# A change to a kernel

A Trainium2 kernel in raw Bass. Each change is traced through the code before it is run; then its result is given, and at the end why.

## The inputs

From the reference program:

~~~python
D_MODEL = 1024
BATCH = 1
SEQ = 2048
DEPTH = 2
DEC_BATCH = 1
DEC_SEQ = 32
PAST_LEN = 512
CHUNK = 64
EPS = 1e-6
H_A = 4
DK_A = 64
DV_A = 128
GATE_RANK_A = 16
GATE_NORM_A = 16.0
W_A = H_A * DV_A
H_B = 8
KVH_B = 2
G_B = H_B // KVH_B
HD_B = 64
W_B = H_B * HD_B
WINDOW = 128
WINDOW_CHUNKS = WINDOW // CHUNK
N_BUCKETS = 32
MAX_DISTANCE = 128
D_INNER_C = 2 * D_MODEL
P_C = 64
H_C = D_INNER_C // P_C
G_C = 4
HPG_C = H_C // G_C
N_C = 128
CONV_W = 4
CONV_DIM = D_INNER_C + 2 * G_C * N_C
N_AB = (DEPTH + 1) // 2
N_CL = DEPTH // 2
SPLIT_AB = (H_A * DK_A, H_A * DK_A, W_A, GATE_RANK_A, W_A, W_B, KVH_B * HD_B, KVH_B * HD_B, W_B)
D_IN_AB = 2 * H_A * DK_A + 2 * W_A + GATE_RANK_A + 2 * W_B + 2 * KVH_B * HD_B
SPLIT_C = (D_INNER_C, CONV_DIM, H_C)
D_IN_C = D_INNER_C + CONV_DIM + H_C
kernel_name = 'hybrid_gla_swa_ssd_stream_step'
F32 = jnp.float32
_drawn_inputs = setup_inputs
def setup_inputs(seed: int = 0) -> dict:
    key = jax.random.key(seed)
    ks = jax.random.split(key, 32)
    def nrm(i, shape, scale):
        return jax.random.normal(ks[i], shape, F32) * scale
    win_rows = min(WINDOW, PAST_LEN)
    dt0 = jnp.exp(jax.random.uniform(ks[20], (N_CL, H_C), F32) * (math.log(0.1) - math.log(0.001)) + math.log(0.001))
    dt_bias = dt0 + jnp.log(-jnp.expm1(-dt0))
    return {
        'x_prompt': nrm(0, (BATCH, SEQ, D_MODEL), 1.0),
        'x_sample': nrm(1, (DEC_BATCH, DEC_SEQ, D_MODEL), 1.0),
        'cache_swa_k': nrm(2, (N_AB, DEC_BATCH, win_rows, KVH_B, HD_B), 1.0),
        'cache_swa_v': nrm(3, (N_AB, DEC_BATCH, win_rows, KVH_B, HD_B), 1.0),
        'state_gla': nrm(4, (N_AB, DEC_BATCH, H_A, DK_A, DV_A), 0.5),
        'state_ssd': nrm(5, (N_CL, DEC_BATCH, H_C, P_C, N_C), 0.5),
        'state_conv': nrm(6, (N_CL, DEC_BATCH, CONV_W - 1, CONV_DIM), 1.0),
        'rms_g': 1.0 + nrm(7, (DEPTH, D_MODEL), 0.02),
        'w_in_ab': nrm(8, (N_AB, D_MODEL, D_IN_AB), D_MODEL ** -0.5),
        'w_gate_up_a': nrm(9, (N_AB, GATE_RANK_A, H_A * DK_A), GATE_RANK_A ** -0.5),
        'b_gate_a': nrm(10, (N_AB, H_A * DK_A), 0.1),
        'g_out_a': 1.0 + nrm(11, (N_AB, DV_A), 0.02),
        'g_q_b': 1.0 + nrm(12, (N_AB, HD_B), 0.02),
        'g_k_b': 1.0 + nrm(13, (N_AB, HD_B), 0.02),
        'sink_b': nrm(14, (N_AB, H_B), 0.5),
        'rel_bias': nrm(15, (N_BUCKETS, H_B), 0.5),
        'w_out_ab': nrm(16, (N_AB, W_A + W_B, D_MODEL), (W_A + W_B) ** -0.5),
        'w_in_c': nrm(17, (N_CL, D_MODEL, D_IN_C), D_MODEL ** -0.5),
        'conv_w_c': nrm(18, (N_CL, CONV_W, CONV_DIM), CONV_W ** -0.5),
        'conv_b_c': nrm(19, (N_CL, CONV_DIM), 0.02),
        'dt_bias_c': dt_bias,
        'a_log_c': jnp.log(jax.random.uniform(ks[21], (N_CL, H_C), F32, 1.0, 16.0)),
        'd_skip_c': 1.0 + nrm(22, (N_CL, H_C), 0.1),
        'g_y_c': 1.0 + nrm(23, (N_CL, D_INNER_C), 0.02),
        'w_out_c': nrm(24, (N_CL, D_INNER_C, D_MODEL), D_INNER_C ** -0.5),
    }
def setup_inputs(seed=0):
    import zlib
    import numpy as np
    out = dict(_drawn_inputs(seed))
    spreads = {}
    factors = {'g_out_a': 4.422, 'g_q_b': 8.0, 'g_k_b': 2.836, 'sink_b': 8.0, 'g_y_c': 4.055}
    for name, (base, spread) in spreads.items():
        noise = np.random.default_rng([zlib.crc32(name.encode()), seed]).standard_normal(out[name].shape)
        drawn = base * np.exp(spread * noise) if base else spread * noise
        out[name] = jnp.asarray(drawn.astype(out[name].dtype))
    for name, factor in factors.items():
        out[name] = (out[name] * factor).astype(out[name].dtype)
    return out
~~~

## The kernel

This version passes the check below. Parts that the changes do not touch are left out, as marked.

~~~python
from contextlib import ExitStack
import numpy as np
import concourse.bass as bass
from concourse import mybir
ALU = mybir.AluOpType
ACT = mybir.ActivationFunctionType
AX = mybir.AxisListType
F32 = mybir.dt.float32
U32 = mybir.dt.uint32
F32R = mybir.dt.float32r
P = 128
DM = 1024
KT = DM // P
SEQ, DEC = 2048, 32
NT = 1 + SEQ // P
EPS = 1e-6
HA, DK, DV, RANK = 4, 64, 128, 16
HB, KVH, HD = 8, 2, 64
NBUCK, WIN = 32, 128
GC, HPG, PC, NC, HC = 4, 8, 64, 128, 32
DI = 2048
# ... lines 22 to 44 left out
V_RMS0, V_RMS1, V_BG, V_GO, V_GQ, V_CB, V_GY = 0, 8, 16, 18, 19, 20, 44
# ... lines 46 to 70 left out
def bc(ap, n):
    a, b = ap.shape
    return ap.unsqueeze(2).to_broadcast([a, b, n])
# ... lines 74 to 77 left out
def c_weights(region):
    raw, r = region
# ... lines 80 to 90 left out
def program(nc, a, o):
    ctx = ExitStack()
    with ctx:
# ... lines 94 to 99 left out
        c["vec"] = sb("vec", [P, V_ROWS])
# ... lines 101 to 107 left out
        c["acol"] = sb("acol", [HC, 1])
# ... lines 109 to 122 left out
        d["yT"] = nc.dram_tensor("yT", [NT, P, DI // P, P], F32).ap()
# ... lines 124 to 142 left out
def setup(nc, a, c, d, w, psum):
    with ExitStack() as ctx:
# ... lines 145 to 158 left out
        def weights(eng, k):
            raw = w["raw_a"][:, k, :]
            eng.dma_start(raw[:, 0:QB], wv[k][:, 0:QB]).then_inc(c["wa_in"][k], 16)
            eng.dma_start(raw[:, QB:A_W], wv[k][:, KB:ZB]).then_inc(c["wa_in"][k], 16)
# ... lines 163 to 193 left out
        def _(dve):
            dve.wait_ge(s["params_in"], 16 * n_in)
            nc.vector.tensor_copy(trep[:, :, :], bc(table[:, :], P)).then_inc(s["table_spread"], 1)
# ... lines 197 to 199 left out
            for k, (dst, n) in enumerate(((c["vec"], V_ROWS), (c["convw"], TAPS * CT), (c["convs"], 3 * CT))):
                dve.wait_ge(s["cols_full"], k + 1)
                nc.vector.tensor_copy(dst[:, :], psum[k][:, 0:n]).then_inc(s["cols_copied"], 1)
            dve.wait_ge(s["cols_copied"], 3)
# ... lines 204 to 211 stand in the diff
        def _(act):
            for dst, src in params[1::2]:
                act.dma_start(dst, src).then_inc(s["params_in"], 16)
# ... lines 215 to 218 left out
            nc.scalar.activation(c["acol"][:, :], alog[:, :], ACT.Exp).then_inc(s["exp_a"], 1)
# ... lines 220 to 222 left out
        def _(pe):
# ... lines 224 to 227 left out
            for k, (src, n) in enumerate(((rows, V_ROWS), (wrows, TAPS * CT), (srows, 3 * CT))):
# ... lines 229 to 235 left out
        self.sample = self.fixed and t == 0
        self.R = DEC if self.sample else P
# ... lines 238 to 251 left out
def layer_gla(nc, a, o, c, d, w, psum):
    with ExitStack() as ctx:
# ... lines 254 to 299 left out
        def _(sp):
            wv = a["w_in_ab"][0].rearrange("(k p) n -> k p n", p=P)
            def next_weights():
                sp.wait_ge(c["skew_out"], 16)
                for k in range(KT):
                    raw = w["raw_b"][:, k, :]
                    sp.dma_start(raw[:, 0:512], wv[k][:, QB:KB]).then_inc(c["wb_in"][k], 16)
                    sp.dma_start(raw[:, 512:DM], wv[k][:, ZB:D_AB]).then_inc(c["wb_in"][k], 16)
# ... lines 308 to 354 left out
        def _(act):
            A = nc.scalar.activation
            cx, cg, co = (Chain(act, y) for y in (s["act_x"], s["act_g"], s["act_o"]))
            def weights_high():
                for k in range(KT):
                    act.wait_ge(w_in[k], 32 if k else 48)
                    A(wh[:, k, :], raw_a[:, k, :], ACT.Copy, scale=c["vec"][:, V_RMS0 + k:V_RMS0 + k + 1]).then_inc(s["w_high"], 1)
            def norm_x(x):
# ... lines 363 to 369 left out
                A(st[0:R, 3:4], st[0:R, 2:3], ACT.Exp, scale=-0.5).then_inc(s["rs_x"], 1)
                act.wait_ge(s["rstd_x"], t + 1)
                A(xn[0:R, :], xin[0:R, :], ACT.Copy, scale=st[0:R, 5:6]).then_inc(s["xn_made"], 1)
            def high(x):
# ... lines 374 to 376 left out
                for i in range(2):
                    act.wait_ge(s["h_full"], 2 * x.t + i + 1)
                    A(hh[x.buf][:, 4 * i:4 * i + 4, 0:x.R], B_H[i][:, :].rearrange("p (k r) -> p k r", k=4)[:, :, 0:x.R],
                      ACT.Copy).then_inc(s["h_high"], 1)
            def queries_keys(x):
                act.wait_ge(s["qk_full"], x.t + 1)
                since(act, s["qkt_full"], x, 1)
                A(qk[0:x.R, :], B_QK[0:x.R, :], ACT.Copy).then_inc(s["qk_copied"], 1)
            def values(x):
# ... lines 386 to 388 left out
                A(vg[x.buf][0:R, 512:512 + A_VG], B_VG[0:R, 0:A_VG], ACT.Copy).then_inc(s["vg_copied"], 1)
# ... lines 390 to 392 left out
                A(vg[x.buf][0:R, 0:512], B_V0[0:R, :], ACT.Copy).then_inc(s["v0_copied"], 1)
            def gate_low(x):
                act.wait_ge(s["glt_full"], x.t + 1)
                A(glow[:, 0:x.R], B_G[0:RANK, 0:x.R], ACT.Copy).then_inc(s["glow_copied"], 1)
            def gate_logs(x):
# ... lines 398 to 405 left out
                A(lsp[:, :, 0:R], lsp[:, :, 0:R], ACT.Ln, bias=1.0).then_inc(s["g_ln"], 1)
            def decays(x):
                t, R = x.t, x.R
                act.wait_ge(s["b_scal"], t + 1)
                since(act, s["att_full"], x, 1)
                since(act, s["kd_full"], x, 1)
                since(act, s["s_new"], x, 1)
                for j in range(2):
                    A(eq[:, j, 0:R], bcum[:, j, 0:R], ACT.Exp, scale=1 / 16.0, bias=bsc[:, 0, j:j + 1])
                    A(ek[:, j, 0:R], bcum[:, j, 0:R], ACT.Exp, scale=-1 / 16.0, bias=bsc[:, 1, j:j + 1])
                    A(ekd[:, j, 0:R], bcum[:, j, 0:R], ACT.Exp, scale=-1 / 16.0, bias=bsc[:, 2, j:j + 1])
                A(ebl[:, :, :], bsc[:, 1:3, :], ACT.Exp).then_inc(s["eb_made"], 1)
            def gate_exp(x):
# ... lines 419 to 421 left out
                A(za[x.buf][0:x.R, :], B_ZA[0:x.R, :], ACT.Tanh, scale=0.5).then_inc(s["za_tanh"], 1)
                act.preload_act_table_set("natural_log_exp_and_others")
            def keys_turned(x):
                act.wait_ge(s["kd_full"], x.t + 1)
                since(act, s["sup_full"], x, 1)
                A(kd[0:x.R, :, :], B_KD[0:x.R, 0:2 * P].rearrange("p (j k) -> p j k", j=2), ACT.Copy).then_inc(s["kd_copied"], 1)
# ... lines 428 to 436 left out
            def norm_o(x):
# ... lines 438 to 440 left out
                A(st[0:R, 20:24], st[0:R, 16:20], ACT.Exp, scale=-0.5).then_inc(s["o_ln"], 1)
            def out_high(x):
                act.wait_ge(s["oat_full"], x.t + 1)
                since(act, s["oa_out"], x, 1, 32)
                A(oh[:, :, 0:x.R], B_OAT[:, :].rearrange("p (k r) -> p k r", k=4)[:, :, 0:x.R], ACT.Copy,
                  scale=c["vec"][:, V_GO:V_GO + 1]).then_inc(s["oat_high"], 1)
# ... lines 447 to 481 left out
        def _(dve):
# ... lines 483 to 488 left out
            def weights_low():
                for k in range(KT):
                    dve.wait_ge(s["w_high"], k + 1)
                    V.scalar_tensor_tensor(wl[:, k, :], raw_a[:, k, :], c["vec"][:, V_RMS0 + k:V_RMS0 + k + 1],
                                           wh[:, k, :].bitcast(F32), ALU.mult, ALU.subtract).then_inc(s["w_low"], 1)
# ... lines 494 to 500 left out
            def low(x):
                for i in range(2):
                    dve.wait_ge(s["h_high"], 2 * x.t + i + 1)
                    V.tensor_tensor(hl[x.buf][:, 4 * i:4 * i + 4, 0:x.R],
                                    B_H[i][:, :].rearrange("p (k r) -> p k r", k=4)[:, :, 0:x.R],
                                    hh[x.buf][:, 4 * i:4 * i + 4, 0:x.R].bitcast(F32), ALU.subtract).then_inc(s["h_low"], 1)
# ... lines 507 to 576 left out
            def out_low(x):
                dve.wait_ge(s["oat_high"], x.t + 1)
                V.scalar_tensor_tensor(ol[:, :, 0:x.R], B_OAT[:, :].rearrange("p (k r) -> p k r", k=4)[:, :, 0:x.R],
                                       c["vec"][:, V_GO:V_GO + 1], oh[:, :, 0:x.R].bitcast(F32),
                                       ALU.mult, ALU.subtract).then_inc(s["oat_low"], 1)
# ... lines 582 to 613 left out
        def _(pe):
            M, T = nc.tensor.matmul, nc.tensor.transpose
            def project(out, x, col, n, full):
                for k in range(KT):
                    if x.sample:
                        pe.wait_ge(s["w_low"], k + 1)
# ... lines 620 to 728 left out
def layer_swa(nc, a, o, c, d, w, psum):
    with ExitStack() as ctx:
        def sb(name, shape, dtype=F32):
            return ctx.enter_context(nc.sbuf_tensor(name, shape, dtype))
        bias = sb("bias", [P, HB, 2 * P])
# ... lines 734 to 737 left out
        raw = w["raw_b"]
# ... lines 739 to 879 left out
                ins = nc.gpsimd.tensor_scalar(wdt[:, k, :], wdt[:, k, :], c["vec"][:, V_RMS1 + k:V_RMS1 + k + 1], None, ALU.mult)
# ... lines 881 to 896 left out
        def _(act):
# ... lines 898 to 962 left out
            def time_step(x):
# ... lines 964 to 969 left out
                A(dtw[:, 1, 0:R], dtw[:, 1, 0:R], ACT.Ln, bias=1.0).then_inc(s["dt_ln"], 1)
            def squares(x):
# ... lines 972 to 980 left out
                A(st[0:R, 44:54], st[0:R, 34:44], ACT.Exp, scale=-0.5).then_inc(s["qb_ln"], 1)
            def window_gate(x):
# ... lines 983 to 985 left out
                A(zb[x.buf][0:x.R, :], B_ZB[0:x.R, :], ACT.Tanh, scale=0.5).then_inc(s["zb_tanh"], 1)
                act.preload_act_table_set("natural_log_exp_and_others")
            def keys_turned(x):
# ... lines 989 to 992 left out
                A(vcur[0:R, :], kvin[0:R, P:2 * P], ACT.Copy).then_inc(s["v_copied"], 1)
# ... lines 994 to 996 left out
                A(kz[HD:P, :, 1, P:P + R], kp[HD:P, :, 0:R], ACT.Copy).then_inc(s["kz_made"], 1)
            def start(x, n):
# ... lines 999 to 1004 left out
                A(kz[HD:P, :, 1, 0:P], B_KT[HD:P, 0:KVH * P].rearrange("p (j r) -> p j r", j=KVH), ACT.Copy).then_inc(s["kcache_kept"], 1)
# ... lines 1006 to 1010 left out
            def step(x, n, m):
                first = x.fixed and x.t == 0
# ... lines 1013 to 1052 left out
        def _(dve):
# ... lines 1054 to 1060 left out
            def weights_low(k):
                dve.wait_ge(s["w_high"], k + 1)
                if k < KT:
                    V.scalar_tensor_tensor(wl[:, k, :], raw[:, k, :], c["vec"][:, V_RMS0 + k:V_RMS0 + k + 1],
                                           wh[:, k, :].bitcast(F32), ALU.mult, ALU.subtract).then_inc(s["w_low"], 1)
                else:
                    V.tensor_tensor(vl[:, k - KT, :], raw[:, k - KT, :], vh[:, k - KT, :].bitcast(F32), ALU.subtract).then_inc(s["w_low"], 1)
            def scores(x):
# ... lines 1069 to 1078 left out
                for b in range(4):
                    dve.wait_ge(s["sc_full"], 4 * t + 2 * (b // 2) + 2)
                    h = 4 * (b // 2) + b % 2
                    V.tensor_tensor(sc[0:R, h:h + 3:2, 0:nk],
                                    B_SC[b][0:R, :].rearrange("p (f k) -> p f k", f=2)[:, :, 0:nk],
                                    bias[0:R, h:h + 3:2, 0:nk], ALU.add).then_inc(s["sc_added"], 1)
# ... lines 1085 to 1089 left out
            def window_sums(x):
# ... lines 1091 to 1097 left out
                V.tensor_tensor(z3, z3, bc(st3[0:R, 24:32], HD), ALU.mult).then_inc(s["zw_made"], 1)
            def weights_turned(x, half):
                R = x.R
                dve.wait_ge(s["pt_full"], 2 * x.t + half + 1)
                if half == 0:
                    since(dve, s["pv_full"], x, 1, 2)
                V.tensor_copy(pT[half][0:R, 1, :, 0:R],
                              B_PT[2 * half + 1][0:R, :].rearrange("p (h r) -> p h r", h=4)[:, :, 0:R]).then_inc(s["pt1_copied"], 1)
# ... lines 1106 to 1110 left out
            def ob_low(x):
                dve.wait_ge(s["ob_high"], x.t + 1)
                V.tensor_tensor(ol[:, 4:8, 0:x.R], og_of(x)[:, :, 0:x.R],
                                oh[:, 4:8, 0:x.R].bitcast(F32), ALU.subtract).then_inc(s["ob_low"], 1)
            def channel_weights_low():
                for k in range(KT):
                    dve.wait_ge(c["x_high"], k + 1)
                    V.scalar_tensor_tensor(xl[:, k, :], xr[:, k, :], c["vec"][:, V_RMS1 + k:V_RMS1 + k + 1],
                                           xh[:, k, :].bitcast(F32), ALU.mult, ALU.subtract).then_inc(c["x_low"], 1)
# ... lines 1120 to 1144 left out
            def x1_low(x):
                t, R = x.t, x.R
                since(dve, s["hT_out"], x, 1, 32)
                for k in range(2):
                    dve.wait_ge(s["h2_high"], 2 * t + k + 1)
                    V.tensor_tensor(h1l[:, 4 * k:4 * k + 4, 0:R], h1T[:, 4 * k:4 * k + 4, 0:R],
                                    h1h[:, 4 * k:4 * k + 4, 0:R].bitcast(F32), ALU.subtract).then_inc(s["h2_half"], 1)
# ... lines 1152 to 1159 left out
                cdt(V.tensor_scalar(dtw[:, 2, 0:R], dtac[:, 0, 0:R], c["acol"][:, 0:1], None, ALU.mult))
# ... lines 1161 to 1175 left out
            def window_in(x):
# ... lines 1177 to 1180 left out
                V.tensor_tensor(qn[0:R, :].rearrange("p (h e) -> p h e", h=HB),
                                B_QB[0:R, :].rearrange("p (h e) -> p h e", h=HB),
                                bc(st3[0:R, 0:8], HD), ALU.mult).then_inc(s["qn_made"], 1)
# ... lines 1184 to 1199 left out
            def queries_turned(x):
                dve.wait_ge(s["qtr_full"], x.t + 1)
                since(dve, s["sc_full"], x, 1, 4)
                V.tensor_scalar(qT[:, :, 0:x.R], B_QT[:, :].rearrange("p (k r) -> p k r", k=4)[:, :, 0:x.R],
                                c["vec"][:, V_GQ:V_GQ + 1], None, ALU.mult).then_inc(s["qT_made"], 1)
# ... lines 1205 to 1214 left out
            def step(x, n, m):
                first = x.fixed and x.t == 0
# ... lines 1217 to 1263 left out
        def _(pe):
            M, T = nc.tensor.matmul, nc.tensor.transpose
            def project(out, x, col, full, lo=0, hi=KT):
                for k in range(lo, hi):
                    if x.sample:
                        pe.wait_ge(s["w_low"], k + 1)
# ... lines 1270 to 1294 left out
            def turn_weights(x, half):
                R = x.R
                pe.wait_ge(s["p_made"], 2 * x.t + half + 1)
# ... lines 1298 to 1303 left out
            def weighted(x, half):
                R = x.R
                pe.wait_ge(s["pt0_copied"], 2 * x.t + half + 1)
                pe.wait_ge(s["pt1_copied"], 2 * x.t + half + 1)
# ... lines 1308 to 1315 left out
            def partial(x, n, lo, hi):
                for k in range(lo, hi):
                    if x.sample:
                        pe.wait_ge(s["w_low"], KT + k + 1)
# ... lines 1320 to 1391 left out
            def step(x, n, m):
                first = x.fixed and x.t == 0
# ... lines 1394 to 1440 left out
def layer_c(nc, a, o, c, d, region, wc, psum):
    with ExitStack() as ctx:
# ... lines 1443 to 1450 left out
        acb = sb("acb", [P, HPG, P])
        dtk = sb("dtk", [P, 2 * HPG])
# ... lines 1453 to 1455 left out
        ed = sb("ed", [P, HPG, P])
        cbm = sb("cbm", [P, P])
# ... lines 1458 to 1464 left out
        yT = sb("yT_t", [P, 4, P])
# ... lines 1466 to 1468 left out
        eac = sb("eac", [P, HPG])
        eal = sb("eal", [P, HPG])
        st = sb("st_c", [P, 8])
# ... lines 1472 to 1478 stand in the diff
        block = ctx.enter_context(nc.Block())
        (B_U, B_Z, B_YT, B_XT, B_CB, B_INTER, B_INTRA, B_SUP, B_STATE) = (
            psum[0:2], psum[2], psum[3], psum[4], psum[5], psum[6], psum[7], psum[4], psum[3])
        SLOT_W = (GW, GW + NC, 0, P, 2 * P, 3 * P)
        slot_ct = lambda g, i: (16 + g, 20 + g, 4 * g, 4 * g + 1, 4 * g + 2, 4 * g + 3)[i]
        class Half:
            def __init__(self, g, v, odd, first, par):
                self.g, self.v, self.first, self.par = g, v, first, par
                self.slots = (3, 4, 5) if odd else (0, 1, 2)
                self.lo = self.slots[0]
                self.c0 = 0 if first else UP - 3
                self.h0 = 0 if first or par else DEC
                self.n = 2 * P + (DEC if first else 0)
        class Unit:
            def __init__(self, g, t, ph):
                self.g, self.t, self.ph, self.u = g, t, ph, NT * g + t
                self.sample = isinstance(t, int) and t == 0
                self.last = isinstance(t, int) and t == NT - 1
                self.R = DEC if self.sample else P
                self.buf = (g + ph) % 2
                self.par = 0 if self.sample or ph in (1, 2) else 1
# ... lines 1500 to 1512 left out
        def done(eng, sem, x, n=1):
            if x is not None:
                eng.wait_ge(sem, n * (x.u + 1))
        def alone(x):
            return x.g + 1 == GC and isinstance(x.t, int) and x.t >= NT - 2
        def earlier(x):
            if x is None or x.sample and x.g == 0:
                return None
            return Unit(x.g - 1, NT - 1, 0) if x.sample else Unit(x.g, x.t - 1, (x.ph + 3) % 4)
# ... lines 1522 to 1534 left out
        def _(sp):
# ... lines 1536 to 1538 left out
                                 src[t].rearrange("p (k r) -> p k r", k=KT)[:, :, 0:R]).then_inc(s[f"h_in{par}"], 16)
            def load_pair(t, par, first):
                if first:
                    load_tile(par, 0, 0, DEC)
# ... lines 1543 to 1550 stand in the diff
            def store(x):
                done(sp, s["yT_made"], x)
                sp.dma_start(d["yT"][x.t][:, 4 * x.g:4 * x.g + 4, 0:x.R], yT[:, :, 0:x.R]).then_inc(s["y_out"], 16)
            def state(g, k, dst):
                sp.wait_ge(s["srow_made"], 2 * g + k + 1)
                sp.dma_start(dst[0, 0, g * HPG:(g + 1) * HPG].rearrange("(q h) p n -> (h p) q n", h=2), srow[:, :, :]).then_inc(s["state_out"], 16)
            def first_state(g):
                if g:
                    sp.wait_ge(s["s0_full"], g)
                sp.dma_start(s0[:, :, :], a["state_ssd"][0, 0, g * HPG:(g + 1) * HPG].rearrange("(q h) p n -> (h p) q n", h=2)).then_inc(s["s0_in"], 16)
            def start(first):
                first_state(0)
                load_pair(1, 0, True)
                load_ac(first, None)
                load_pair(3, 1, False)
            def step(cur, nxt, prv):
                g, t = cur.g, cur.t
                if cur.ph % 2 and not (g + 1 == GC and isinstance(t, int) and t >= NT - 4):
                    done(sp, s["z_full"], nxt)
# ... lines 1570 to 1591 left out
            sp.wait_ge(s["y_out"], 16 * GC * NT)
            sp.wait_ge(s["state_out"], 32 * GC)
        @block.gpsimd
        def _(pool):
# ... lines 1596 to 1598 left out
            def fresh(g, odd):
                for lo, hi, ct in parts(g, odd):
                    copy(ub[:, lo:hi, 0:3], c["convs"][:, :].rearrange("p (j c) -> p c j", j=3)[:, ct:ct + hi - lo, :])
                nc.gpsimd.memset(ub[:, 3 * odd:3 * odd + 3, DEC + 3:UP], 0.0).then_inc(s["tail_set"], 1)
            def turned(v, odd):
                pool.wait_ge(s["conv_made"], v + 1)
                pool.sem_inc(s["pool_step"], 1)
            def carry(odd):
                copy(ub[:, 3 * odd:3 * odd + 3, DEC + 3:UP], ub[:, 3 * odd:3 * odd + 3, UW - 3:UW]).then_inc(s["tail_set"], 1)
            for odd in range(2):
                fresh(0, odd)
            for g in range(GC):
# ... lines 1611 to 1615 left out
                with pool.Fori(2, NT - 3, 2) as t:
                    for odd in range(2):
                        turned(16 * g + t + odd, odd)
                        carry(odd)
                for odd in range(2):
                    turned(16 * g + NT - 3 + odd, odd)
# ... lines 1622 to 1629 left out
        def _(act):
            link = Chain(act, s["act_norm"])
            A = nc.scalar.activation
            rms = lambda k: c["vec"][:, V_RMS1 + k:V_RMS1 + k + 1]
            def gate(x, before):
# ... lines 1635 to 1651 stand in the diff
                act.wait_ge(s["uj_made"], 3 * h.v + 3)
                if x is not None:
                    done(act, s["inter_full"], earlier(earlier(x)))
                for i in h.slots:
                    ct = slot_ct(h.g, i)
                    ins = A(acc[h.par][:, i, h.c0:AW], ub[:, i, h.c0 + 3:UW], ACT.Identity, scale=c["convw"][:, 3 * CT + ct:3 * CT + ct + 1],
                            bias=c["vec"][:, V_CB + ct:V_CB + ct + 1])
# ... lines 1659 to 1667 left out
            def norm(x):
# ... lines 1669 to 1672 left out
                A(st[0:R, 3:4], st[0:R, 2:3], ACT.Exp, scale=-0.5).then_inc(s["y_ln"], 1)
                done(act, s["y_rstd"], x)
                A(yn[0:R, :], yb[0:R, :], ACT.Copy, scale=st[0:R, 5:6]).then_inc(s["yn_made"], 1)
                act.preload_act_table_set("exp_and_others")
            def weights_high(g):
                act.wait_ge(c["wx_in"], 48 * (g + 1))
                act.wait_ge(s["uj_full"], 48 * g)
                for k in range(KT):
                    A(xh[:, k, :], xr[:, k, :], ACT.Copy, scale=rms(k)).then_inc(c["x_high"], 1)
            def gate_weights_high(g):
                for k in range(KT):
                    if k % 4 == 0:
                        act.wait_ge(c[f"wz_in{k // 4}"], 16 * (g + 1))
                    A(zh[:, k, :], zr[:, k, :], ACT.Copy, scale=rms(k)).then_inc(s["zw_high"], 1)
# ... lines 1687 to 1697 stand in the diff
                    first_tap(cur.half, cur)
                if prv is not None:
                    act.preload_act_table_set("natural_log_exp_and_others")
# ... lines 1701 to 1718 stand in the diff
                            weights_high(nxt.g + 1)
                        if nxt.t == NT - 1:
                            gate_weights_high(nxt.g + 1)
            def end(last):
# ... lines 1723 to 1728 stand in the diff
            cv, cy, cw, cn = Chain(dve, s["dve_conv"]), Chain(dve, s["dve_y"]), Chain(dve, s["dve_w"]), Chain(dve, s["dve_norm"])
            V = nc.vector
            heads = lambda ap: ap.rearrange("p (h e) -> p h e", h=HPG)
            rms = lambda k: c["vec"][:, V_RMS1 + k:V_RMS1 + k + 1]
            def first_state(g):
                dve.wait_ge(s["s0_full"], g + 1)
                V.tensor_copy(ST[:, :], B_STATE[:, :]).then_inc(s["st_new"], 1)
            def export(g, k):
                dve.wait_ge(s["exp_full"], 2 * g + k + 1)
# ... lines 1738 to 1750 stand in the diff
                    dve.wait_ge(s["conv0_made"], h.v + 1)
                for tap in which:
                    for i in h.slots:
# ... lines 1754 to 1765 left out
            def heads_sum(x):
                R = x.R
                cy.tile(x.u)
                done(dve, s["intra_full"], x)
# ... lines 1770 to 1777 left out
                cn(V.scalar_tensor_tensor(st[0:R, 4:5], st[0:R, 3:4], -0.5, st[0:R, 3:4], ALU.mult, ALU.mult))
                cn(V.tensor_tensor(st[0:R, 4:5], st[0:R, 4:5], st[0:R, 1:2], ALU.mult))
                V.scalar_tensor_tensor(st[0:R, 5:6], st[0:R, 4:5], 1.5, st[0:R, 3:4], ALU.add, ALU.mult).then_inc(s["y_rstd"], 1)
# ... lines 1781 to 1792 stand in the diff
                V.scalar_tensor_tensor(z, z, 1.0, B_Z[0:x.R, :], ALU.add, ALU.mult).then_inc(s["zs_made"], 1)
# ... lines 1794 to 1799 stand in the diff
                V.tensor_copy(bt[0:R, :], B_CB[0:R, 0:P]).then_inc(s["bt_made"], 1)
                V.tensor_tensor(cbm[0:R, 0:R], B_CB[0:R, P:P + R], c["causal"][0:R, 0:R], ALU.mult).then_inc(s["cbm_made"], 1)
                done(dve, s["e_made"], x)
                done(dve, s["xdt_made"], x)
# ... lines 1804 to 1813 stand in the diff
                done(dve, s["yn_made"], before)
                V.tensor_tensor(heads(yb[0:R, :]), heads(B_INTER[0:R, :]), bc(eac[0:R, :], PC), ALU.mult).then_inc(s["inter_used"], 1)
                dve.wait_ge(s["st_new"], x.st_before)
                cw(V.tensor_tensor(heads(ST[:, :]), heads(ST[:, :]), bc(eal[:, :], PC), ALU.mult))
                done(dve, s["inter_used"], x)
                done(dve, s["xd_made"], x)
                cw(V.tensor_tensor(yb[0:R, :], yb[0:R, :], xd[0:R, :], ALU.add))
                if nxt is not None:
                    gate(nxt)
                done(dve, s["sup_full"], x)
                V.tensor_tensor(ST[:, :], ST[:, :], B_SUP[:, :], ALU.add).then_inc(s["st_new"], 1)
            def weights_low(g):
                for k in range(KT):
                    dve.wait_ge(c["x_high"], KT * g + k + 1)
                    V.scalar_tensor_tensor(xl[:, k, :], xr[:, k, :], rms(k), xh[:, k, :].bitcast(F32), ALU.mult, ALU.subtract).then_inc(c["x_low"], 1)
            def gate_weights_low(g):
                for k in range(KT):
                    dve.wait_ge(s["zw_high"], KT * g + k + 1)
                    V.scalar_tensor_tensor(zl[:, k, :], zr[:, k, :], rms(k), zh[:, k, :].bitcast(F32), ALU.mult, ALU.subtract).then_inc(s["zw_low"], 1)
            def start(first):
# ... lines 1834 to 1837 left out
                activated(h)
                gate(first)
            def step(cur, nxt, prv):
# ... lines 1841 to 1847 stand in the diff
                    taps(h, (2,))
                if prv is not None:
                    norm(prv)
# ... lines 1851 to 1858 stand in the diff
                        weights_low(nxt.g + 1)
                    if nxt.t == NT - 1:
                        gate_weights_low(nxt.g + 1)
                if cur.sample:
                    export(cur.g, 0)
                    V.memset(ST[:, :], 0.0).then_inc(s["st_new"], 1)
                if cur.last:
                    export(cur.g, 1)
                    if nxt is not None:
                        first_state(nxt.g)
            def end(last):
# ... lines 1870 to 1876 stand in the diff
            M, T = nc.tensor.matmul, nc.tensor.transpose
            def first_state(g):
                pe.wait_ge(s["s0_in"], 16 * g + 16)
# ... lines 1880 to 1884 left out
            def export(x, before, k):
                pe.wait_ge(s["st_new"], x.st_before + 1)
                done(pe, s["yT_made"], before)
# ... lines 1888 to 1890 left out
            def gate(x, before):
                done(pe, s["zs_made"], before)
                for k in range(KT):
                    if x.sample:
                        pe.wait_ge(s["zw_low"], KT * x.g + k + 1)
                    for p, (h, wt) in enumerate(((hh, zh), (hh, zl), (hl, zh))):
# ... lines 1897 to 1906 left out
            def channels(h, x, part):
                v = h.v
                if part == 0:
                    if h.lo == 0:
                        if h.first:
                            pe.wait_ge(s["h_in0"], 288 * h.g + 96)
                        elif h.par:
                            pe.wait_ge(s["h_in1"], 256 * h.g + 16 * (x.t + 3))
                        else:
                            pe.wait_ge(s["h_in0"], 288 * h.g + 96 + 16 * (x.t + 1))
                    if not isinstance(v, int) or v:
                        pe.wait_ge(s["uj_made"], 3 * v)
                if h.first:
                    for n in ((0, 1), (2,))[part]:
                        if n == 2:
                            pe.wait_ge(s["uj_made"], 3 * v + 1)
                        slot(h, h.slots[n], B_U[n % 2][:, 0:h.n]).then_inc(s["uj_full"], 1)
                elif part == 0:
                    slot(h, h.lo, B_U[0][:, 0:2 * P])
                    slot(h, h.lo + 1, B_U[0][:, 2 * P:4 * P]).then_inc(s["uj_full"], 2)
                else:
                    slot(h, h.lo + 2, B_U[1][:, 0:2 * P]).then_inc(s["uj_full"], 1)
            def turned(x):
                R = x.R
                done(pe, s["yn_made"], x)
                for k in range(4):
                    ins = T(B_YT[:, k * P:k * P + R], yn[0:R, k * P:(k + 1) * P], c["ident"][0:R, 0:R])
                ins.then_inc(s["ytr_full"], 1)
# ... lines 1935 to 1942 left out
            def step(cur, nxt, prv):
# ... lines 1944 to 1956 left out
                ins.then_inc(s["xtr_full"], 1)
                done(pe, s["cbm_made"], prv)
                T(B_CB[0:R, 0:P], y[:, 0, off:off + R], c["ident"][:, :])
                M(B_CB[0:R, P:P + R], y[:, 0, off:off + R], y[:, 1, off:off + R], start=True, stop=True).then_inc(s["cb_full"], 1)
# ... lines 1961 to 1970 left out
                ins.then_inc(s["intra_full"], 1)
# ... lines 1972 to 1985 left out
def project_c(nc, a, o, c, d, region, wc, psum):
    with ExitStack() as ctx:
        def sb(name, shape, dtype=F32):
            return ctx.enter_context(nc.sbuf_tensor(name, shape, dtype))
        K, N = DI // P, DM // 2
        k3 = lambda ap: ap.rearrange("p (k n) -> p k n", k=K)
        raw = (wc[0], k3(region[0][:, K * N:2 * K * N]))
        high = (k3(region[1][:, 0:K * N]), sb("wout_high1", [P, K, N], F32R))
        low_half = (wc[1], k3(region[1][:, K * N:2 * K * N]))
        yT = [sb(f"yT_in{i}", [P, K, P]) for i in range(2)]
# ... lines 1996 to 2005 left out
        def _(sp):
            def load_y(x):
                since(sp, s["y_low"], x, 2)
                sp.dma_start(yT[x.buf][:, :, 0:x.R], d["yT"][x.t][:, :, 0:x.R]).then_inc(y_in[x.buf], 16)
# ... lines 2010 to 2013 left out
            def store(x):
                sp.wait_ge(s["sum_made"], 2 * x.t + 2)
                y = o["y_prompt"][0].rearrange("(t r) m -> t r m", r=P)
                sp.dma_start(o["y_sample"][0] if x.sample else y[x.t - 1], x1[x.buf][0:x.R, :]).then_inc(sum_out[x.buf], 16)
            def start(x, n):
                load_y(x)
                load_x(x)
                sp.dma_start(raw[1], a["w_out_c"][0].rearrange("(k p) n -> p k n", p=P)[:, :, N:DM]).then_inc(s["wc1_in"], 16)
# ... lines 2022 to 2028 left out
            for i, dst in enumerate((o["conv_sample"], o["conv_prompt"])):
# ... lines 2030 to 2035 left out
        def _(act):
            def y_high(x):
                act.wait_ge(y_in[x.buf], 8 * x.nth2)
                since(act, s["sum_full"], x, 2, 2)
                nc.scalar.activation(yh[x.buf][:, :, 0:x.R], yT[x.buf][:, :, 0:x.R], ACT.Copy).then_inc(s["y_high"], 1)
            def start(x, n):
                for n in range(2):
                    act.wait_ge((c["wc_in"], s["wc1_in"])[n], 16)
# ... lines 2044 to 2050 stand in the diff
                pass
            tiles(start, step, end, act)
        @block.vector
        def _(dve):
# ... lines 2055 to 2058 left out
            def low(x):
                dve.wait_ge(s["y_high"], x.t + 1)
                V.tensor_tensor(yl[x.buf][:, :, 0:x.R], yT[x.buf][:, :, 0:x.R], yh[x.buf][:, :, 0:x.R].bitcast(F32),
                                ALU.subtract).then_inc(s["y_low"], 1)
# ... lines 2063 to 2067 left out
                    V.tensor_tensor(y, y, B_SUM[x.buf][n][0:x.R, :], ALU.add).then_inc(s["sum_made"], 1)
            def start(x, n):
                for n in range(2):
                    for k in range(K):
# ... lines 2072 to 2078 stand in the diff
            tiles(start, step, sums, dve)
        @block.tensor
        def _(pe):
            def columns(x, n):
                i, R = x.buf, x.R
                since(pe, s["sum_made"], x, 2, 2)
                wh, wl = high[n], low_half[n]
                for k in range(K):
                    if x.sample:
                        pe.wait_ge(s["w_low"], K * n + k + 1)
                    for p, (y, wt) in enumerate(((yh[i], wh), (yh[i], wl), (yl[i], wh))):
# ... lines 2090 to 2110 left out
def constants():
    q, k = np.arange(P), np.arange(2 * P)
    n = 2 * P - 1 - np.arange(REL)
    half, exact = NBUCK // 2, NBUCK // 4
# ... lines 2115 to 2133 left out
    ins = {n: nc.dram_tensor(f"in_{n}", v.shape, F32, kind="ExternalInput").ap() for n, v in arrays.items()}
# ... lines 2135 to 2138 left out
~~~

## The check

Each version is built for the chip and then run in the instruction-level simulator with its race detector on. The run must end, and the outputs must be finite and agree with the reference within bounds. A version can fail by a data race, a semaphore race, a deadlock, NaN or inf, wrong values, a read of memory that it has not written, or a refusal by the build. The simulator fills memory that was never written with NaN and refuses most reads of bytes that still belong to an earlier tile. The race detector takes semaphore waits and drains, with what follows from them, as order. Queue order serves between TensorE's matmuls and transposes, except in the row-tile case below; on another engine it does not order a compute instruction's write after an earlier compute instruction's read, whatever the distance. It also counts as data races, when nothing orders them, two engines on one PSUM bank and 32-partition quadrant, reads included; two matmuls from different row tiles of one tiling mode into one bank and quadrant; and two Pool instructions in which different Q7 cores both read or both write the same 16 partitions, the cores being counted from each operand's start partition. A wait on an engine's compute instruction covers its earlier compute instructions. Most reads of SBUF or PSUM bytes last written under another tensor's name are refused, padding included.

## Change 1, to the kernel above

~~~diff
--- before.py
+++ after.py
@@ -204,8 +204,6 @@
             nc.vector.tensor_scalar(c["convw"][:, :], c["convw"][:, :], 0.5, None, ALU.mult)
             nc.vector.tensor_scalar(c["vec"][:, V_CB:V_CB + CT], c["vec"][:, V_CB:V_CB + CT], 0.5, None, ALU.mult)
             nc.vector.tensor_scalar(c["vec"][:, V_GO:V_GO + 1], c["vec"][:, V_GO:V_GO + 1], 0.5, None, ALU.mult)
-            dve.wait_ge(s["exp_a"], 1)
-            nc.vector.tensor_scalar(c["acol"][:, :], c["acol"][:, :], -1.0, None, ALU.mult)
             dve.wait_ge(s["cols_copied"], 1)
             nc.vector.tensor_scalar(c["vec"][:, V_GQ:V_GQ + 1], c["vec"][:, V_GQ:V_GQ + 1], HD ** -0.5, None, ALU.mult)
         @block.scalar
@@ -1472,7 +1470,7 @@
         s = names(nc, "c", """zw_high zw_low h_in0 h_in1 ac_in s0_in
             act_norm dve_conv dve_y dve_w dve_norm pool_chain pool_step tail_set
             uj_full uj_made conv0_made conv_made x_tanh xc_made z_full z_tanh zs_made
-            ed_made e_made xtr_full bt_made cb_full cbm_made m_made xdt_made xd_made xw_made eac_made
+            e_made xtr_full bt_made cb_full cbm_made m_made xdt_made xd_made xw_made eac_made
             inter_full inter_used intra_full intra_used sup_full st_new
             yb_made y_sq y_var y_ln y_rstd yn_made ytr_full yT_made y_out
             s0_full exp_full srow_made state_out""")
@@ -1543,8 +1541,7 @@
                 for i in range(2):
                     load_tile(par, (0 if par else DEC) + P * i, t + i, P)
             def load_ac(x, before):
-                done(sp, s["ed_made"], before)
-                done(sp, s["eac_made"], before)
+                done(sp, s["e_made"], before)
                 done(sp, s["xdt_made"], before)
                 sp.dma_start(acb[:, :, 0:x.R], d["acT"][x.t][x.g * HPG:(x.g + 1) * HPG, 0:x.R].partition_broadcast(P)).then_inc(s["ac_in"], 16)
                 sp.dma_start(dtk[0:x.R, :], d["dtok"][x.t][0:x.R, 2 * HPG * x.g:2 * HPG * (x.g + 1)]).then_inc(s["ac_in"], 16)
@@ -1635,17 +1632,30 @@
                 done(act, s["z_full"], x)
                 done(act, s["yb_made"], before)
                 A(zs[x.buf][0:x.R, :], B_Z[0:x.R, :], ACT.Tanh, scale=0.5).then_inc(s["z_tanh"], 1)
-            def channels(h):
+            def decays(x, before):
+                R = x.R
+                done(act, s["intra_full"], before)
+                for h in range(HPG):
+                    ins = A(ed[0:R, h, 0:R], acb[0:R, h, 0:R], ACT.Exp, scale=-1.0, bias=dtk[0:R, HPG + h:HPG + h + 1])
+                ins.then_inc(s["e_made"], 1)
+            def turned(x, before):
+                done(act, s["ytr_full"], x)
+                done(act, s["y_out"], before, 16)
+                A(yT[:, :, 0:x.R], B_YT[:, :].rearrange("p (k r) -> p k r", k=4)[:, :, 0:x.R], ACT.Copy).then_inc(s["yT_made"], 1)
+            def channels(h, part):
                 v = h.v
-                act.wait_ge(s["tail_set"], v + 1)
+                if part == 0:
+                    act.wait_ge(s["tail_set"], v + 1)
                 if h.first:
-                    for n, i in enumerate(h.slots):
+                    for n in ((0, 1), (2,))[part]:
+                        i = h.slots[n]
                         act.wait_ge(s["uj_full"], 3 * v + n + 1)
                         A(ub[:, i, 3:3 + DEC], B_U[n % 2][:, 0:DEC], ACT.Copy)
                         A(ub[:, i, UP:UW], B_U[n % 2][:, DEC:DEC + 2 * P], ACT.Copy).then_inc(s["uj_made"], 1)
-                else:
+                elif part == 0:
                     act.wait_ge(s["uj_full"], 3 * v + 2)
                     A(ub[:, h.lo:h.lo + 2, UP:UW], B_U[0][:, :].rearrange("p (j r) -> p j r", j=2), ACT.Copy).then_inc(s["uj_made"], 2)
+                else:
                     act.wait_ge(s["uj_full"], 3 * v + 3)
                     A(ub[:, h.lo + 2, UP:UW], B_U[1][:, 0:2 * P], ACT.Copy).then_inc(s["uj_made"], 1)
             def first_tap(h, x):
@@ -1687,11 +1697,13 @@
             def start(first):
                 gate_weights_high(0)
                 h = Half(0, 0, 0, True, 0)
-                channels(h)
+                channels(h, 0)
+                channels(h, 1)
                 first_tap(h, None)
                 tanh(h)
                 gate(first, None)
-                channels(first.half)
+                channels(first.half, 0)
+                channels(first.half, 1)
             def step(cur, nxt, prv):
                 R, g = cur.R, cur.g
                 if cur.half is not None:
@@ -1701,18 +1713,22 @@
                     norm_sum(prv)
                 act.wait_ge(s["st_new"], cur.st_before)
                 done(act, s["ac_in"], cur, 32)
-                A(eac[0:R, :], dtk[0:R, HPG:2 * HPG], ACT.Exp)
-                A(eal[:, :], acb[:, :, R - 1], ACT.Exp).then_inc(s["eac_made"], 1)
-                done(act, s["ed_made"], cur)
-                A(ed[0:R, :, 0:R], ed[0:R, :, 0:R], ACT.Exp).then_inc(s["e_made"], 1)
+                A(eac[0:R, :], dtk[0:R, HPG:2 * HPG], ACT.Exp, scale=-1.0)
+                A(eal[:, :], acb[:, :, R - 1], ACT.Exp, scale=-1.0).then_inc(s["eac_made"], 1)
+                decays(cur, prv)
                 if prv is not None:
                     norm(prv)
                 if cur.half is not None:
                     tanh(cur.half)
                 if nxt is not None:
                     gate(nxt, prv)
-                if nxt is not None and nxt.half is not None and not cur.sample:
-                    channels(nxt.half)
+                h = nxt.half if nxt is not None and not cur.sample else None
+                if h is not None:
+                    channels(h, 0)
+                if prv is not None:
+                    turned(prv, earlier(prv))
+                if h is not None:
+                    channels(h, 1)
                 if nxt is not None:
                     if nxt.g + 1 < GC and isinstance(nxt.t, int):
                         if nxt.t == NT - 2:
@@ -1723,6 +1739,7 @@
                 act.preload_act_table_set("natural_log_exp_and_others")
                 norm_sum(last)
                 norm(last)
+                turned(last, earlier(last))
             steps(act, start, step, end)
         @block.vector
         def _(dve):
@@ -1738,13 +1755,6 @@
                 if g or k:
                     dve.wait_ge(s["state_out"], 16 * (2 * g + k))
                 V.tensor_copy(srow[:, :, :], B_STATE[:, :].rearrange("p (q n) -> p q n", q=4)).then_inc(s["srow_made"], 1)
-            def decays(x):
-                R = x.R
-                done(dve, s["ac_in"], x, 32)
-                for h in range(HPG):
-                    ins = V.tensor_scalar(ed[0:R, h, 0:R], acb[0:R, h, 0:R], dtk[0:R, HPG + h:HPG + h + 1], 0.0,
-                                          ALU.subtract, ALU.min)
-                ins.then_inc(s["ed_made"], 1)
             def taps(h, which):
                 if 2 in which:
                     cv.tile(h.v)
@@ -1781,12 +1791,6 @@
             def variance(x):
                 done(dve, s["y_sq"], x)
                 V.tensor_scalar(st[0:x.R, 1:2], st[0:x.R, 0:1], 1.0 / GW, 4.0 * EPS, ALU.mult, ALU.add).then_inc(s["y_var"], 1)
-            def turned(x, before):
-                R, g = x.R, x.g
-                done(dve, s["ytr_full"], x)
-                done(dve, s["y_out"], before, 16)
-                V.tensor_tensor(yT[:, :, 0:R], B_YT[:, :].rearrange("p (k r) -> p k r", k=4)[:, :, 0:R],
-                                bc(c["vec"][:, V_GY + 4 * g:V_GY + 4 * g + 4], R), ALU.mult).then_inc(s["yT_made"], 1)
             def gate(x):
                 done(dve, s["z_tanh"], x)
                 z = zs[x.buf][0:x.R, :]
@@ -1794,6 +1798,7 @@
             def scan(x, before, nxt):
                 R, g = x.R, x.g
                 cw.tile(x.u)
+                done(dve, s["ac_in"], x, 32)
                 done(dve, s["xtr_full"], x)
                 V.tensor_tensor(heads(xdt[0:R, :]), heads(B_XT[0:R, :]), bc(dtk[0:R, 0:HPG], PC), ALU.mult).then_inc(s["xdt_made"], 1)
                 done(dve, s["cb_full"], x)
@@ -1804,10 +1809,8 @@
                 V.tensor_tensor(heads(xw[0:R, :]), heads(xdt[0:R, :]), bc(ed[0:R, :, R - 1], PC), ALU.mult).then_inc(s["xw_made"], 1)
                 done(dve, s["cbm_made"], x)
                 done(dve, s["xw_made"], x)
-                V.tensor_tensor(ed[0:R, :, 0:R], ed[0:R, :, 0:R], cbm[0:R, 0:R].unsqueeze(1).to_broadcast([R, HPG, R]),
-                                ALU.mult).then_inc(s["m_made"], 1)
-                if alone(x):
-                    turned(before, earlier(before))
+                V.scalar_tensor_tensor(ed[0:R, :, 0:R], ed[0:R, :, 0:R], 1.0, cbm[0:R, 0:R].unsqueeze(1).to_broadcast([R, HPG, R]),
+                                       ALU.min, ALU.mult).then_inc(s["m_made"], 1)
                 V.tensor_tensor(heads(xd[0:R, :]), heads(B_XT[0:R, :]), bc(c["dskip"][0:R, g * HPG:(g + 1) * HPG], PC), ALU.mult).then_inc(s["xd_made"], 1)
                 done(dve, s["inter_full"], x)
                 done(dve, s["eac_made"], x)
@@ -1841,7 +1844,6 @@
                 h = cur.half
                 if prv is not None:
                     heads_sum(prv)
-                decays(cur)
                 if prv is not None:
                     variance(prv)
                 if h is not None:
@@ -1851,8 +1853,6 @@
                 if h is not None:
                     taps(h, (1, 0))
                     activated(h)
-                if prv is not None and not alone(cur):
-                    turned(prv, earlier(prv))
                 scan(cur, prv, nxt)
                 if nxt is not None and nxt.g + 1 < GC and isinstance(nxt.t, int):
                     if nxt.t == NT - 2:
@@ -1870,7 +1870,6 @@
                 heads_sum(last)
                 variance(last)
                 norm(last)
-                turned(last, earlier(last))
             steps(dve, start, step, end)
         @block.tensor
         def _(pe):
@@ -2044,7 +2043,7 @@
                     for k in range(K):
                         if n == 0 and k == 5:
                             y_high(x)
-                        nc.scalar.activation(high[n][:, k, :], raw[n][:, k, :], ACT.Copy).then_inc(s["w_high"], 1)
+                        nc.scalar.activation(high[n][:, k, :], raw[n][:, k, :], ACT.Copy, scale=c["vec"][:, V_GY + k:V_GY + k + 1]).then_inc(s["w_high"], 1)
             def step(x, n, m):
                 y_high(n)
             def end(x):
@@ -2072,7 +2071,8 @@
                         if n == 0 and k == 3:
                             low(x)
                         dve.wait_ge(s["w_high"], K * n + k + 1)
-                        V.tensor_tensor(low_half[n][:, k, :], raw[n][:, k, :], high[n][:, k, :].bitcast(F32), ALU.subtract).then_inc(s["w_low"], 1)
+                        V.scalar_tensor_tensor(low_half[n][:, k, :], raw[n][:, k, :], c["vec"][:, V_GY + k:V_GY + k + 1],
+                                               high[n][:, k, :].bitcast(F32), ALU.mult, ALU.subtract).then_inc(s["w_low"], 1)
             def step(x, n, m):
                 low(n)
                 sums(x)
~~~

### Trace

1. The hunks in order.
- Setup, DVE: the wait on `exp_a` and the negation of `acol` go.
- `names`: `ed_made` goes.
- SP `load_ac`: waits on `e_made` and `xdt_made` of the previous unit instead of `ed_made`, `eac_made`, `xdt_made`; buffers `acb`, `dtk`.
- ACT: new `decays` (writes `ed`), new `turned` (reads PSUM bank 3, writes `yT`), `channels` split in two parts.
- ACT `start`, `step`, `end`: calls rearranged; `eac` and `eal` get `scale=-1.0`.
- DVE: `decays` and `turned` removed; `scan` gains an `ac_in` wait; the product with `cbm` becomes min-then-multiply.
- `project_c`: `V_GY` columns become the scale of the weights in both halves.

2. Is the sign consistent? `acol` stays exp(a_log), positive, so `dtw[:, 2] = dtac * acol` is the negative of its old value. The summing lines after it are left out; a running sum carries the sign through. Old exponents were acb − dtk, dtk and acb's last column. New ones are −acb + dtk, −dtk and −acb: equal values. All three readers printed in layer_c are flipped.

3. Is `acol` ordered for its later reader? ACT writes it in setup and the SWA layer reads it. The DVE edits of `vec` in the same setup block carry no increment and are read in later blocks, so both lean on the block's end. That end is not printed, and the removed negation itself had no increment. The dropped wait does not guard the following line, which waits on `cols_copied`.

4. `load_ac` overwrites `acb` and `dtk`. Readers of unit u: ACT `eac`, `eal`, then eight Exp instructions, the last incrementing `e_made`; DVE `xdt`, with `xdt_made`. A wait on the last Exp covers the earlier ACT instructions, so `eac` and `eal` are covered without `eac_made`. `bc(dtk[0:R, 0:HPG], PC)` is the only DVE reader left, covered by `xdt_made`. DVE now waits for `ac_in` >= 32(u+1) itself before that read; for u=0 that is 32, both loads complete. Load u+1 cannot start until `xdt_made` and `e_made` reach u+1, so no later DMA can help meet an earlier wait.

5. `ed` on ACT. Earlier users for unit u−1: ACT write, DVE `xw` reading column R−1, DVE in-place product, PE intra matmuls. ACT waits on `intra_full` of `prv`; the intra lines preceding it are partly left out, but the matmul consumes the product, hence `m_made`, and `xw_made` was waited on by DVE before that product. For the first unit `done` skips None, and `ed` has no earlier user. For unit u, DVE does `done(dve, s["e_made"], x)` before reading. One increment per unit: value u+1. Closed.

6. Operands: each Exp has `scale=-1.0` and bias `dtk[0:R, HPG + h:HPG + h + 1]`, a [R,1] fp32 column, legal for an ACTIVATE. For R=32 both `acb` and `dtk` hold the 32 columns and rows that are read. `scalar_tensor_tensor` takes two SBUF tensors from partition 0 with immediate 1.0; same quadrant, so no hang condition.

7. Does the missing clamp before Exp hurt? For keys later than the query, −ac_q + ac_k is positive. With a up to 16 and dt near 0.15 for the largest biases, the sum over 128 tokens reaches some hundreds, above 88, so Exp yields +inf in the non-causal triangle. `ALU.min` with 1.0 turns that to 1, and `cbm` is exactly 0 there because of `c["causal"]`; 1 × 0 = 0. No inf × 0 occurs, as the min is applied first. `xw` reads `ed` unclamped, but only at query R−1, where every exponent is at most about 0. So inf lives in `ed` between `e_made` and `m_made` and reaches no result. Whether the simulator objects to an infinite intermediate is not fixed by the check's text, which asks for finite outputs; this stays as a risk.

8. Bank 3 is `B_YT` and also `B_STATE`. PE `turned(x)` waits only on `yn_made(x)`. Is ACT's read for x−1 over by then? ACT issues `turned(x−1)` in the step before `norm(x)`, so the `yn_made` increment covers it. Can ACT's read meet the DVE read in `export`? PE `export` does `done(pe, s["yT_made"], before)` before writing, so ACT's read of `prv` has ended; DVE reads after `exp_full`. The next transpose needs `yn_made(cur)`, which needs `y_rstd(cur)`, issued by DVE after `export` and `first_state`. Ordered both ways.

9. `yT`: ACT waits for `y_out` at 16(u) from the preceding unit's store, and `store` waits on `yT_made`. One store is in flight at most. `yn` rewriting: ACT waited on `ytr_full(x−1)` in its own `turned` before `norm(x)`. The removed DVE waits lose nothing here.

10. Deadlock? ACT's order is decays, norm(prv), tanh, gate(nxt), channels part 0, turned(prv), channels part 1. PE `turned(prv)` needs only `yn_made`, issued earlier on ACT. PE part 1 for a first half waits for `uj_made` 3v+1, set by ACT part 0, before `turned`. PE `export` is what waits for `yT_made(prv)`. In the sample step h is None, so ACT needs z_full(nxt) first. `export` also needs the state update, and DVE calls `gate(nxt)` before that update, so z_full(nxt) must already precede it. In the last step ACT also needs PE channels part 0 of `nxt.half`; where PE issues it relative to `export` is in left-out lines. In the end path `turned(last)` follows `norm(last)`.

11. `channels` parts: first half waits 3v+1, 3v+2, then 3v+3, with one increment each; otherwise 3v+2 with increment 2, then 3v+3 with 1. Totals stay 3 per half and `start` calls both parts. `first_tap` still waits for 3v+3, and it runs in the next step.

12. WAR on DVE writes after removing its blocks: `xdt`, `cbm` and `ed` of `prv` are released by `intra_full` in `heads_sum`, which stays. `eac` and `eal` are guarded by ACT's `st_new` wait, which stays.

13. `project_c`: store places group g, block k at 4g+k; old scale was `V_GY + 4g + k`, new is `V_GY + k` with k in 0..15 and weight rows "(k p) n". Same index. High is round(raw·g), low is raw·g − high with the same fp32 column. `vec` belongs to the program's context and setup wrote it, so it is live. ACT scale and DVE scalar are [128,1] columns; legal.

14. Weighing: no printed line gives a race, a wrong sign or a wrong index. The open risks are the infinite intermediate of step 7 and the hidden PE order in the last step. The riskiest new access is ACT's read of bank 3, closed by `done(pe, s["yT_made"], before)` and the ACT order before `yn_made`. The forecast is a pass, with inf in `ed` the likeliest way to fail.

Verdict before the run: it passes the check (chance of passing: 64 in 100).

### Result

The version produced NaN or inf.

~~~text
NonfiniteError: dt.float32@acb_set+768:[[1024, 128], [1, 128]]_acted has 15 nonfinite elements, 0.091552734375%
~~~

## Trying a fix

Step 7 found it. `+768` is head 6 of `acb` (6 × 128), row step 1024; 15 of 16384 `Exp` results overflow. `ALU.min` comes too late: the exponent must be clamped before `Exp`, on ACT to keep DVE relieved.

~~~diff
--- before.py
+++ after.py
@@ -1471,5 +1471,5 @@
             act_norm dve_conv dve_y dve_w dve_norm pool_chain pool_step tail_set
             uj_full uj_made conv0_made conv_made x_tanh xc_made z_full z_tanh zs_made
-            e_made xtr_full bt_made cb_full cbm_made m_made xdt_made xd_made xw_made eac_made
+            ed_made e_made xtr_full bt_made cb_full cbm_made m_made xdt_made xd_made xw_made eac_made
             inter_full inter_used intra_full intra_used sup_full st_new
             yb_made y_sq y_var y_ln y_rstd yn_made ytr_full yT_made y_out
@@ -1636,7 +1636,11 @@
                 R = x.R
                 done(act, s["intra_full"], before)
+                act.wait_ge(s["ed_made"], 2 * x.u + 1)
                 for h in range(HPG):
-                    ins = A(ed[0:R, h, 0:R], acb[0:R, h, 0:R], ACT.Exp, scale=-1.0, bias=dtk[0:R, HPG + h:HPG + h + 1])
-                ins.then_inc(s["e_made"], 1)
+                    ins = A(ed[0:R, h, 0:R], acb[0:R, h, 0:R], ACT.Relu, bias=eac[0:R, h:h + 1])
+                ins.then_inc(s["ed_made"], 1)
+                done(act, s["ed_made"], x, 2)
+                A(ed[0:R, :, 0:R], ed[0:R, :, 0:R], ACT.Exp, scale=-1.0).then_inc(s["e_made"], 1)
+                A(eac[0:R, :], eac[0:R, :], ACT.Exp).then_inc(s["eac_made"], 1)
             def turned(x, before):
                 done(act, s["ytr_full"], x)
@@ -1714,6 +1718,6 @@
                 act.wait_ge(s["st_new"], cur.st_before)
                 done(act, s["ac_in"], cur, 32)
-                A(eac[0:R, :], dtk[0:R, HPG:2 * HPG], ACT.Exp, scale=-1.0)
-                A(eal[:, :], acb[:, :, R - 1], ACT.Exp, scale=-1.0).then_inc(s["eac_made"], 1)
+                A(eac[0:R, :], dtk[0:R, HPG:2 * HPG], ACT.Copy, scale=-1.0).then_inc(s["ed_made"], 1)
+                A(eal[:, :], acb[:, :, R - 1], ACT.Exp, scale=-1.0)
                 decays(cur, prv)
                 if prv is not None:
~~~

`Relu(acb - dtk)` is never negative, so `Exp` with scale -1.0 stays within 1, and causal values are unchanged. `eac` holds the negated column until the `Relu` reads end. `ed_made` rises by two per unit, each awaited on ACT; `e_made` still covers all ACT reads of `acb` and `dtk`. New risks are `Relu` in the active table set and the later `eac_made`. A second fault, hidden so far in the moved `turned`, weighs more. Chance of passing: 77 in 100.

The patched version passed the check.

The run confirms that clamping ahead of `Exp` lifts the refusal, and it shows no second fault; the patched version was not run on a chip. By the code's arithmetic change 1 already gave the same product with `cbm`, so the patch only quiets the check. The positive `acol` and the move to ACT stay. Given up is the one-pass `Exp`: ACT makes a second pass over `ed` with two waits, and `eac_made` now follows `e_made`. The `ALU.min` with 1.0 is left redundant; a plain multiply could replace it.

## Why change 1 failed

The deciding rule, shown by the message, is that the simulator refuses a nonfinite result of an ACT activation (`_acted`), so the later `ALU.min` never gets to act. Before the change, DVE's `ALU.subtract, ALU.min` with 0.0 bounded every exponent ahead of Exp.

By the code's arithmetic only the checker objects. On a chip this is not run.

The trace in hindsight. Step 7 worked out the overflow correctly but let it go: "Whether the simulator objects to an infinite intermediate is not fixed by the check's text, which asks for finite outputs". The check's text also lists "NaN or inf" among the ways a version fails and does not limit it to the outputs, so the step read only half of the text.

Following the inf to a harmless zero settles the values and not this check. Its own estimate, exponents of some hundreds against a limit of 88, made the inf close to certain for a head with both a large a and a large dt bias. Step 14 named the right likeliest failure yet ranked it below a pass. The PE order that step 10 left open belongs to lines left out; the patched version leaves the moved `turned` in place and passed.

To carry over. When a change moves a clamp from before an Exp to after it, compute the largest unclamped exponent over masked elements too; under a check that refuses inf on the way, an overflow there fails even if a later min and a zero mask would erase it.
